# A change to a kernel

A Trainium2 kernel in raw Bass. Each change is traced through the code before it is run; then its result is given, and at the end why.

## The inputs

From the reference program:

~~~python
D_MODEL = 1024
BATCH = 1
SEQ = 128
DEPTH = 1
DEC_BATCH = 1
DEC_SEQ = 512
PAST_LEN = 256
GRID_W = 64
HEAD_DIM = 64
HEADS_A = 8
KV_HEADS_A = 2
GROUP_A = HEADS_A // KV_HEADS_A
HEADS_B = 4
VDIM_B = 2 * HEAD_DIM
WIDTH_A = HEADS_A * HEAD_DIM
WIDTH_B = HEADS_B * VDIM_B
N_EXPERTS = 16
EXPERT_DIM = 1024
CAPACITY_FACTOR = 2
Q_BLOCK = 128
ROPE_THETA = 10000.0
EPS = 1e-6
SPLIT_SIZES = (HEADS_A * HEAD_DIM, KV_HEADS_A * HEAD_DIM, KV_HEADS_A * HEAD_DIM,
               HEADS_B * 2 * HEAD_DIM, HEADS_B * 2 * HEAD_DIM, HEADS_B * VDIM_B,
               D_MODEL, D_MODEL)
IN_WIDTH = sum(SPLIT_SIZES)
kernel_name = 'hybrid_diffusion_gqa_diffattn_ecmoe_step'
~~~

The reference program's inputs, by name, type and shape:

~~~text
x_prompt: float32 [1, 128, 1024]
x_sample: float32 [1, 512, 1024]
cache_attn_k: float32 [1, 1, 256, 2, 64]
cache_attn_v: float32 [1, 1, 256, 2, 64]
cache_diff_k: float32 [1, 1, 256, 4, 2, 64]
cache_diff_v: float32 [1, 1, 256, 4, 128]
c: float32 [1, 1024]
c_ctx: float32 [1024]
w_mod: float32 [1, 1024, 6144]
b_mod: float32 [1, 6144]
g_attn_norm: float32 [1, 1024]
g_ffn_norm: float32 [1, 1024]
w_in: float32 [1, 1024, 4352]
g_q_norm: float32 [1, 64]
g_k_norm: float32 [1, 64]
lambda_q1: float32 [1, 4, 64]
lambda_k1: float32 [1, 4, 64]
lambda_q2: float32 [1, 4, 64]
lambda_k2: float32 [1, 4, 64]
g_diff_norm: float32 [1, 128]
w_branch_a: float32 [1, 512, 1024]
w_branch_b: float32 [1, 512, 1024]
w_out: float32 [1, 1024, 1024]
w_router: float32 [1, 1024, 16]
w_exp_gate: float32 [1, 16, 1024, 1024]
w_exp_up: float32 [1, 16, 1024, 1024]
w_exp_down: float32 [1, 16, 1024, 1024]
g_final: float32 [1024]
~~~

## The kernel

This version passes the check below. Parts that the changes do not touch are left out, as marked.

~~~python
from contextlib import ExitStack
import concourse.bass as bass
from concourse import mybir
F32 = mybir.dt.float32
F32R = mybir.dt.float32r
U32 = mybir.dt.uint32
ALU = mybir.AluOpType
ACT = mybir.ActivationFunctionType
AX = mybir.AxisListType
P = 128
D = 1024
KD = D // P
LAT, CTX = 512, 128
TOK = LAT + CTX
NT = TOK // P
NTL = LAT // P
PAST = 256
HD = 64
HA, KVA = 8, 2
HB = 4
# ... lines 21 to 30 left out
NW = 512
CH = 2048
HALF = CH // 2
NRAW, NHL = 4, 6
ESLOT = 20
SETS = 3
# ... lines 37 to 46 left out
FREED_BY = {"qa": "dve", "qb": "act", "kv": "dve", "kb": "act", "vb": "act"}
for _n in GN[5:]:
    FREED_BY[_n] = "act" if _n[0] == "g" else "dve"
def sets_of(n):
# ... lines 51 to 59 stand in the diff
    for _q in range(chunks_of(_j)):
        STREAM.append(("gemm", _j, _q))
        STREAM += [("mod", _n, _r) for _n, _r in MODS_AFTER.get((_j, _q), [])]
CHUNK = {_e: _n for _n, _e in enumerate(STREAM)}
FIRST = CHUNK["gemm", 0, 0]
PART1 = CHUNK["part", 1, 0]
LOADS = list(range(PART1)) + [FIRST] + list(range(PART1, FIRST)) + list(range(FIRST + 1, len(STREAM)))
def gemm_half(j, hh):
    return 2 * CHUNK["gemm", j, hh // 2] + hh % 2
def halves_of(j):
    return 2 * chunks_of(j)
DENSE_HALVES = 2 * len(STREAM)
HALVES_B = gemm_half(5, 0)
# ... lines 73 to 84 stand in the diff
MOD_TURNS = [e for e in TURN_LIST if e[0] != "merged"]
MOD_COUNT = {e: 5 + n for n, e in enumerate(MOD_TURNS)}
MODS_DONE = 4 + len(MOD_TURNS)
GC = 12 * EG
# ... lines 89 to 94 left out
for _n in range(1, NE - 1):
    EXPERT_BLOCKS += [("g", _n), ("d", _n - 1), ("u", _n)]
EXPERT_BLOCKS += [("d", NE - 2), ("g", NE - 1), ("u", NE - 1), ("d", NE - 1)]
FIRST_CHUNK = {b: 4 * n for n, b in enumerate(EXPERT_BLOCKS)}
# ... lines 99 to 101 left out
U_LAST = {m: max(s for s, u in enumerate(UNITS) if u[0] == m) for m in range(MAPS)}
LAG = 2
PREP = {m: max(-1, NT * (m // 2) - 4 + m % 2) for m in range(MAPS)}
QUERY_SLOTS = {PREP[m] for m in range(2, MAPS)}
PUS = [(p, t) for p in range(PAIRS) for t in range(NT)]
# ... lines 107 to 112 left out
for _i in range(-1, SLOTS):
# ... lines 114 to 119 left out
    if 0 <= _i - LAG < len(PUS):
        _p, _t = PUS[_i - LAG]
        P_PIECES[_i - LAG] = []
        _tiles = range((KTL if _t < NTL else 1) * (2 if _p < PLAIN else 1))
        for _o in range(0, len(_tiles), 4):
# ... lines 125 to 138 left out
T_ID, T_IOTA, T_SLAT, T_SCTX, T_EPS, T_NH, T_ONES = 0, 128, 192, 193, 194, 195, 196
T_KEPT = 200
T_SB, T_MEAN, T_COS, T_SIN = 202, 458, 586, 842
T_SELM, T_SELP = 1098, 1100
T_W = 1104
# ... lines 144 to 170 left out
def build(nc, x_prompt, x_sample, cache_attn_k, cache_attn_v, cache_diff_k, cache_diff_v, c, c_ctx,
          w_mod, b_mod, g_attn_norm, g_ffn_norm, w_in, g_q_norm, g_k_norm, lambda_q1, lambda_k1,
# ... lines 173 to 176 left out
    with ctx:
        def sb(name, shape, dt=F32):
            return ctx.enter_context(nc.sbuf_tensor(name, shape, dt))
        def sem(name):
            return ctx.enter_context(nc.semaphore(name))
        tab = sb("tab", [P, T_KEPT])
# ... lines 183 to 188 stand in the diff
        ss = sb("ss", [P, NT])
        rs = sb("rs", [P, NT])
        q_ss = sb("q_ss", [P, NT, HA])
        q_rs = sb("q_rs", [P, NT, HA])
        neg_max = sb("neg_max", [P, 8])
        row_sum = sb("row_sum", [P, 8])
        row_inv = sb("row_inv", [P, 8])
        lam = sb("lam", [P, 3 * HB])
        g_dif = sb("g_dif", [P, 1])
        aff_n = sb("aff_n", [P, NT, NE])
        gates = sb("gates", [P, EG, SETS])
        rows = sb("rows", [P, SETS, NE], U32)
        rows_t = sb("rows_t", [P, NE], U32)
        rows_c = sb("rows_c", [P, 1], U32)
        ss_l = sb("ss_l", [P, 10])
        base = nc.sbuf_base + (-nc.sbuf_base) % 32
        room = nc.sbuf_usable_end - base
        def at(name, offset, shape, dt=F32):
            size = 4
            for n in shape[1:]:
                size *= n
            assert offset + size <= room, (name, offset + size, room)
            return nc.alloc_sbuf_tensor_at(name, shape, dt, offset=base + offset)
        NCH = len(STREAM)
        ident = tab[:, T_ID:T_ID + P]
        eps = tab[:, T_EPS:T_EPS + 1]
        c_t = vec_t[:, 0:2 * KD].rearrange("p (v k) -> p k v", v=2)
        minus_half = tab[:, T_NH:T_NH + 1]
        one = tab[:, T_ONES:T_ONES + 1]
        RING = 151584
        w_hi = at("w_hi", RING, [P, NHL, HALF], F32R)
        raw = at("raw", RING + 24576, [P, NRAW, CH])
# ... lines 221 to 241 left out
        lam_w = at("lam_w", T0 + 8704, [P, 4, HB, HD])
        k_raw = at("k_raw", T0 + 20992, [P, 2, KMAPS, HD])
        k_cache = at("k_cache", 71680, [P, KMAPS, 2, HD])
        tab2 = at("tab2", T0 + 29184, [P, T_W - T_KEPT])
        probs = [at(f"probs{n}", o, [P, KTL * P]) for n, o in enumerate((0, 69120, 72192, 3072, T0 + 20992, T0 + 24064))]
# ... lines 247 to 257 left out
        mt_hi = at("mt_hi", 81920, [P, KD, TOK], F32R)
        mt_lo = at("mt_lo", 102400, [P, KD, TOK], F32R)
        sigs = [at("sig0", 112640, [P, NT, NW]), at("sig1", 122880, [P, NT, NW])]
        merges = [at("merged0", 92160, [P, NT, NW]), at("merged1", 133120, [P, NT, NW])]
# ... lines 262 to 271 stand in the diff
        x2_t = [at("x2_t0", 122880, [P, 4, TOK]), at("x2_t1", 103680, [P, 4, TOK])]
        squares2 = at("squares2", 117760, [P, D])
        aff_t = at("aff_t", 0, [NE, TOK])
        left = at("left", 2560, [NE, TOK])
# ... lines 276 to 310 left out
        x_l = at("x_l", 57344, [P, D])
        sq_l = at("sq_l", 81920, [P, D])
        g_fin = at("g_fin", 143360, [P, D])
# ... lines 314 to 319 left out
        x1_dram = nc.dram_tensor("x1_dram", [TOK, D], F32).ap()
        x2_dram = nc.dram_tensor("x2_dram", [TOK + CAPC, 4, QROW], F32).ap()
        mods_dram = nc.dram_tensor("mods_dram", [D, 4], F32).ap()
# ... lines 323 to 325 left out
        def bank(b, lo=0, hi=512, rows=slice(None)):
            return ps[rows, 512 * b + lo:512 * b + hi]
        s_actfn = sem("s_actfn"); s_vecfn = sem("s_vecfn"); s_vecturn = sem("s_vecturn"); s_modq = sem("s_modq"); s_tab = sem("s_tab"); s_tab2 = sem("s_tab2"); s_vec = sem("s_vec"); s_x = [sem(f"s_tokens{t}") for t in range(NT)]
        s_bc = sem("s_bc"); s_router = sem("s_router")
        s_raw = [sem(f"s_raw{n}") for n in range(NRAW)]
        s_slot = [sem(f"s_slot{n}") for n in range(ESLOT)]
# ... lines 332 to 338 stand in the diff
        s_qsq = sem("s_qsq"); s_qss = sem("s_qss"); s_qrs = sem("s_qrs"); s_vah = sem("s_vah")
        s_dve = sem("s_dve"); s_pool = sem("s_pool");
        s_qn = sem("s_qn"); s_kan = sem("s_kan"); s_ktr = sem("s_ktr"); s_kev = sem("s_kev")
        s_kc = sem("s_kc"); s_kpair = sem("s_kpair"); s_vc = sem("s_vc"); s_vac = sem("s_vac")
        s_qt = sem("s_qt")
        s_sc = sem("s_sc"); s_max = sem("s_max"); s_exp = sem("s_exp");
        s_nrm = sem("s_nrm"); s_c1 = sem("s_c1"); s_comb = sem("s_comb"); s_ptr = sem("s_ptr")
        s_ph = sem("s_ph"); s_pl = sem("s_pl"); s_pv = sem("s_pv"); s_oev = sem("s_oev");
        s_ysq = sem("s_ysq"); s_yms = sem("s_yms"); s_yn = sem("s_yn")
        s_yh = sem("s_yh"); s_yl = sem("s_yl")
        s_mrg = sem("s_mrg"); s_mtr = sem("s_mtr"); s_mth = sem("s_mth"); s_mtl = sem("s_mtl")
        s_graw = [sem(f"s_graw{n}") for n in range(4)]; s_gacc = sem("s_gacc"); s_gate2 = sem("s_gate2")
        s_gb = sem("s_gb"); s_xr = sem("s_xr")
        s_x1 = sem("s_x1"); s_rawf = sem("s_rawf"); s_x1out = sem("s_x1out"); s_ss2 = sem("s_ss2"); s_rs2 = sem("s_rs2")
        s_xf = sem("s_xf"); s_x2t = sem("s_x2t"); s_x0 = sem("s_x0")
        s_lgt = sem("s_lgt"); s_rt = sem("s_rt"); s_x2e = sem("s_x2e"); s_x2d = sem("s_x2d");
        s_affc = sem("s_affc")
        s_rowf = sem("s_rowf"); s_rowt = sem("s_rowt")
        s_quarter = sem("s_quarter"); s_affp = sem("s_affp"); s_x2out = sem("s_x2out")
        s_xgd = [sem("s_xgd0"), sem("s_xgd1")]; s_xgt = sem("s_xgt"); s_xe = sem("s_xe"); s_xe0 = sem("s_xe0"); s_xt0 = sem("s_xt0"); s_xg0 = [sem(f"s_xg0{v}") for v in range(SETS)]
        s_silu2 = sem("s_silu2"); s_hm = sem("s_hm"); s_ht2 = sem("s_ht2")
        s_front = sem("s_front"); s_xl2 = sem("s_xrows"); s_last = sem("s_last"); s_lss = sem("s_lss")
        s_lrs = sem("s_lrs"); s_lout = sem("s_lout")
        s_fss = sem("s_fss"); s_frs = sem("s_frs"); s_fy = sem("s_fy")
        s_out = sem("s_out"); s_kout = sem("s_kout"); s_htf = sem("s_htf"); s_kn = sem("s_kn")
        s_q2 = [sem("s_q2a"), sem("s_q2b")]; s_yme = sem("s_yme");
# ... lines 365 to 403 left out
        raw_count = [0] * NCH
# ... lines 405 to 422 left out
        def split_hi(act, h):
            if h % 2 == 0:
                if h // 2 == FIRST:
                    act.wait_ge(s_rawf, 16)
                else:
                    act.wait_ge(s_raw[(h // 2) % NRAW], raw_count[h // 2])
            n = SPLIT_OF[h]
            if n >= NHL:
                act.wait_ge(s_half, SPLITS[n - NHL] + 1)
            act.activation(w_hi[:, n % NHL, :], raw_half(raw, h), ACT.Copy).then_inc(s_hi, 1)
# ... lines 433 to 458 left out
        def query_part(dst, m, part):
            n = Q_PIECES[m][part]
            cols = slice(0, LAT) if part == 0 else slice(LAT, TOK)
            return dst[:, m % 4, cols], turn_bank(n, cols.stop - cols.start)
        def prob_buffer_free(eng, s):
            u = s - 6
            i = u // 2
            if PUS[i][0] < PLAIN:
                eng.wait_ge(s_ptr, P_PIECES[i][-1 if u % 2 else len(P_PIECES[i]) // 2] + 1)
            elif u % 2:
                eng.wait_ge(s_comb, i - PLAIN * NT + 1)
            else:
                eng.wait_ge(s_ptr, P_PIECES[i][-1] + 1)
        def product_bank(j, t):
            return (NT * j + t - (1 if j >= 5 else 0)) % NB6
        def wait_product(eng, j, t):
            if t < NT - 1:
                eng.wait_ge(s_acc, (NT - 1) * j + t + 1)
            else:
# ... lines 478 to 485 stand in the diff
            return ps[:, 512 * b:512 * (b + SETS)].rearrange("p (v n) -> p v n", v=SETS)[:, :, 0:256]
        def expert_rows(n, kind, q):
            w = {"g": w_exp_gate, "u": w_exp_up, "d": w_exp_down}[kind]
# ... lines 489 to 492 left out
        def _(sp):
            xs = x_sample[0].rearrange("(t p) d -> t p d", p=P)
            def gate_chunk(n):
                q = n % 2
                sp.dma_start(raw_gate[n].rearrange("p (k n) -> p k n", k=4), columns(w_mod[0], NW * (10 + n // 2), NW, 4 * q, 4))\
                  .then_inc(s_graw[n], 16)
            for n in LOADS:
                parts = chunks[n]
                if n == CHUNK["gemm", 14, 1]:
                    sp.wait_ge(s_half, gemm_half(11, 3) + 1)
                    for q in range(4):
                        gate_chunk(q)
                if n == HALVES_B // 2 + 3:
                    for m in range(MAPS):
# ... lines 507 to 509 left out
                        elif m > 1:
                            if m == 2:
                                sp.wait_ge(s_half, HALVES_B)
# ... lines 513 to 522 left out
                    sp.wait_ge(s_pv, len(BLOCKS))
                if n == FIRST:
                    (rows, src), = parts
                    sp.dma_start(raw_first.rearrange("p (k n) -> p k n", k=src.shape[1]), src).then_inc(s_rawf, 16)
# ... lines 527 to 533 stand in the diff
                        dst = raw[rows, n % NRAW, :].rearrange("p (k s n) -> p k s n", k=k, s=2)
                        for kk in range(k):
                            sp.dma_start(dst[:, kk, :, :], src[:, kk, :, :]).then_inc(s_raw[n % NRAW], 16)
                    else:
                        sp.dma_start(raw[rows, n % NRAW, :].rearrange("p (k n) -> p k n", k=k), src)\
                          .then_inc(s_raw[n % NRAW], 16)
                if n == 0:
                    sp.dma_start(tab[:, :], constants[:, 0:T_KEPT]).then_inc(s_tab, 16)
# ... lines 542 to 544 left out
            for kind, n in EXPERT_BLOCKS:
                for q in range(4):
                    c = FIRST_CHUNK[kind, n] + q
                    if c == 6:
                        for t in range(NT):
                            sp.wait_ge(s_x0, t + 1)
                            sp.dma_start(x1_dram[t * P:(t + 1) * P, 0:NW], x_r[:, t, 0:NW]).then_inc(s_x1out, 16)
                    if c >= ESLOT:
                        sp.wait_ge(s_half, DENSE_HALVES + c - ESLOT + 1)
                    elif c == 0:
                        sp.wait_ge(s_half, gemm_half(12, 1) + 1)
# ... lines 556 to 564 stand in the diff
                        sp.wait_ge(s_half, gemm_half(14, 1) + 1)
                    elif c == 10:
                        sp.wait_ge(s_half, DENSE_HALVES)
                    elif c == 13:
                        sp.wait_ge(s_lgt, 2)
                        for t in range(NT):
                            sp.wait_ge(s_x1, t + 1)
                            sp.dma_start(x1_dram[t * P:(t + 1) * P, NW:D], x_r[:, t, NW:D]).then_inc(s_x1out, 16)
                    elif c == 16:
# ... lines 574 to 578 left out
                        sp.wait_ge(s_post, MODS_DONE + 1)
# ... lines 580 to 602 left out
        def _(pe):
            def product(j, stat_hi, stat_lo, after_half=None, before_half=None, before_tile=None):
# ... lines 605 to 607 left out
                for hh in range(0 if j else 3, nh):
# ... lines 609 to 613 left out
                    if (j, hh) == (5, 0):
# ... lines 615 to 618 left out
                        first_gates(1, range(NT)).then_inc(s_half, 1)
                        after_half(0)
                        continue
                    for t in range(NT):
# ... lines 623 to 629 left out
                        for kk in range(per):
                            k = per * hh + kk
                            first, last = k == 0, k == kt - 1
                            tt = slice(t * P, (t + 1) * P)
                            pe.matmul(b, stat_hi(k, tt), hi[:, kk, :], start=first, stop=False)
                            pe.matmul(b, stat_hi(k, tt), lo[:, kk, :], start=False, stop=False)
# ... lines 636 to 659 stand in the diff
                for kk in range(2):
                    for f in range(2):
                        g, o = 2 * kk + f, kk * D + f * NW
                        mm = pe.matmul(bank(PART_BANKS[p], rows=slice(32 * g, 32 * g + 2)), c_t[:, 2 * q + kk, :],
                                       raw[:, chunk % NRAW, o:o + NW], start=(q == 0), stop=(q == KD // 2 - 1))
                mm.then_inc(s_half, 2)
            def part_turn(p):
                pe.wait_ge(s_row, 2 * p + 2)
                if p:
                    pe.wait_ge(s_mod, 2 * p)
                for i in range(4):
                    mm = pe.matmul(bank(6, 4 * i, 4 * i + 4), mod_row[:, p, i * P:(i + 1) * P],
                                   tab2[:, T_SELP - T_KEPT:T_SELP - T_KEPT + 4], start=True, stop=True)
                mm.then_inc(s_post, 2)
# ... lines 674 to 683 left out
            def turn(event):
                before = TURN_LIST.index(event) - 1
                if before < 0:
                    pe.wait_ge(s_yme, 2 * HB)
                elif TURN_LIST[before][0] == "merged":
                    pe.wait_ge(s_mtl, TURN_LIST[before][1] + 1)
                else:
                    pe.wait_ge(s_mod, MOD_COUNT[TURN_LIST[before]])
                n = event[1]
                if event[0] == "bias":
                    pe.wait_ge(s_rt, 4)
                    pe.matmul(bank(6, 0, 2 * KD * NE), ones_m[:, :], router_b[:, :, :, :].rearrange("p v k e -> p (v k e)"),
                              start=True, stop=True).then_inc(s_post, 1)
                    return
                if event[0] == "merged":
                    pe.wait_ge(s_mrg, n + 1)
                    for i in range(4):
                        mm = pe.transpose(bank(6, i * P, (i + 1) * P), merges[n // NT][:, n % NT, i * P:(i + 1) * P],
# ... lines 702 to 715 stand in the diff
            pe.transpose(bank(5, 0, 81), vec[:, :], ident[0:81, 0:81]).then_inc(s_vecturn, 1)
            pe.wait_ge(s_vecfn, 1)
            pe.wait_ge(s_dve, 2)
            def spin(n):
# ... lines 720 to 819 left out
            def scores(s):
# ... lines 821 to 828 left out
                if t < NTL:
                    for f in range(2):
                        rows = slice(HD * f, HD * f + HD)
                        mm = pe.matmul(bank(b + f, 0, KEY_PAIRS * P), q_t[rows, m % 4, tt], keys_t[rows, x, :],
                                       start=True, stop=True)
                else:
                    rows = slice(HD * (x % 2), HD * (x % 2) + HD)
# ... lines 836 to 852 left out
            def values(blk, kts):
                p, b = BLOCKS[blk]
                n = 2 * P if b < 2 else P
                if kts[0] in (0, KTL):
                    last = P_PIECES[BLK_END[blk]][-1]
                    pe.wait_ge(s_ph, pieces_before("act", last))
                    if pieces_before("dve", last):
                        pe.wait_ge(s_pl, pieces_before("dve", last))
                    if blk:
                        pe.wait_ge(s_oev, blk)
                for kt in kts:
                    flags = {"start": kt in (0, KTL), "stop": kt in (KTL - 1, KTL)}
                    if p < PLAIN:
                        for v in range(2):
                            rows = slice(v * HD, (v + 1) * HD)
                            mm = pe.matmul(bank(7, 0, n, rows), va_n[:, V_TILE[kt] if kt < KTL else kt, rows],
                                           p_t[:, b, v * KTL + kt, :] if b < 2 else p_ctx[:, v, :], **flags)
                    else:
                        h = p - PLAIN
                        mm = pe.matmul(bank(7, 0, n), vb_n[:, V_TILE[kt] if kt < KTL else kt, h * P:(h + 1) * P],
                                       p_t[:, b, kt, :] if b < 2 else p_ctx[:, 0, :], **flags)
                if kts[-1] in (KTL - 1, KTL):
                    mm.then_inc(s_pv, 1)
# ... lines 876 to 891 left out
            for i in range(SLOTS):
# ... lines 893 to 908 left out
                if i == len(PUS) - 1:
                    pe.wait_ge(s_exp, len(UNITS))
                    pe.wait_ge(s_lo, SPLIT_OF[gemm_half(5, 0)] + 1)
# ... lines 912 to 921 left out
            def head_mean(h):
                pe.wait_ge(s_ysq, h + 1)
                if h:
                    pe.wait_ge(s_yme, 2 * h)
# ... lines 926 to 928 left out
                mean = tab2[:, T_MEAN - T_KEPT:T_MEAN - T_KEPT + P]
# ... lines 930 to 932 left out
            def turn_rows(n):
# ... lines 934 to 939 left out
                elif n == NT:
                    pe.wait_ge(s_mod, MODS_DONE)
# ... lines 942 to 946 left out
                mm.then_inc(s_x2t, 1)
            def route(t):
                if t == NT - 1:
# ... lines 950 to 957 stand in the diff
                                   router_s[:, t // NTL, k, :], x2_t[k // 4][:, k % 4, t * P:(t + 1) * P], start=(k < 4), stop=(k >= 4))
                if t >= NTL - 1:
                    mm.then_inc(s_lgt, 1)
            for j in range(5, 15):
                name = GN[j]
                def before_tile(hh, t):
# ... lines 964 to 967 left out
                    if (j, hh, t) in TURNS:
                        turn(TURNS[j, hh, t])
# ... lines 970 to 975 left out
                elif name[0] == "w":
                    if j in (6, 8):
                        pe.wait_ge(s_yl, 4 if j == 6 else 8)
# ... lines 979 to 983 left out
            def gate_spread():
# ... lines 985 to 989 left out
                mm.then_inc(s_post, 1)
# ... lines 991 to 1086 left out
        def _(act):
# ... lines 1088 to 1107 left out
            for k in range(KD):
                if k % 4 == 0:
                    act.wait_ge(s_scale, k // 4 + 1)
                act.activation(ht[:, HT_HI[k], 0:LAT], x_t[:, k, 0:LAT], ACT.Identity, scale=scale1[:, k, 0:1],
                               bias=mod_t[:, k, 0:1])
# ... lines 1113 to 1337 left out
            for v in range(SETS):
                act.wait_ge(s_xt0, v + 1)
                for k in range(KD):
                    act.activation(xe[:, 0, v, k, :], xt[:, v, k, :], ACT.Identity, scale=mods_q[:, k, v // 2:v // 2 + 1],
                                   bias=mods_q[:, k, 2 + v // 2:3 + v // 2]).then_inc(s_xe0, 1)
# ... lines 1343 to 1346 left out
            def finish_rms(i):
# ... lines 1348 to 1353 left out
                act.activation(rs[:, t:t + 1], ss[:, t:t + 1], ACT.Sqrt, bias=eps, scale=1.0 / D).then_inc(s_frs, 1)
# ... lines 1355 to 1357 left out
            def latent_rms(v):
                act.wait_ge(s_vecturn, 3 + v)
                act.activation(ss_l[:, 4 + v:5 + v], bank(3, v, v + 1), ACT.Sqrt, bias=eps, scale=1.0 / D).then_inc(s_lss, 1)
# ... lines 1361 to 1369 left out
            act.activation(ss_l[con, 1:2], ss_l[con, 0:1], ACT.Sqrt, bias=eps[con, :], scale=1.0 / D).then_inc(s_lss, 1)
# ... lines 1371 to 1375 left out
        def _(dve):
            n_own = [0]
            def own(n=1):
                n_own[0] += n
                return n_own[0]
            for p in range(2):
                dve.memset(bank(PART_BANKS[p]), 0.0).then_inc(s_dve, 1)
            own(2)
# ... lines 1384 to 1389 stand in the diff
                dve.wait_ge(s_half, KD * p + KD)
                dve.tensor_copy(mod_row[:, p, :], bank(PART_BANKS[p])).then_inc(s_row, 2)
            def part_bias(p):
                dve.wait_ge(s_post, 2 * p + 2)
                dve.tensor_tensor(mod_t[:, 0:16, :].rearrange("p (s h i) v -> p s h i v", s=2, h=2)[:, :, p],
                                  bank(6, 0, 16).rearrange("p (i f v) -> p f i v", f=2, v=2),
                                  vec_t[:, 32:48].rearrange("p (s h i) -> p s h i", s=2, h=2)[:, :, p].unsqueeze(3)
                                  .broadcast_to([P, 2, 4, 2]), ALU.add).then_inc(s_mod, 2)
            def part_scale(p):
                dve.wait_ge(s_mod, 2 * p + 2)
                k = slice(4 * p, 4 * p + 4)
                dve.scalar_tensor_tensor(scale1[:, k, :], mod_t[:, 8 + 4 * p:12 + 4 * p, :], 1.0,
                                         vec_t[:, 16 + 4 * p:20 + 4 * p].unsqueeze(2).broadcast_to([P, 4, 2]),
                                         ALU.add, ALU.mult).then_inc(s_scale, 1)
            def add_bias(j, count):
                dve.wait_ge(s_post, count)
                dve.tensor_tensor(mod_t[:, 4 * j:4 * j + 4, :], bank(6, 0, 8).rearrange("p (i v) -> p i v", v=2),
                                  vec_t[:, 32 + 4 * j:36 + 4 * j].unsqueeze(2).broadcast_to([P, 4, 2]), ALU.add)\
                   .then_inc(s_mod, 1)
            def scale_of(scale, k0, g):
                dve.scalar_tensor_tensor(scale[:, :, :], mod_t[:, k0:k0 + KD, :], 1.0,
                                         vec_t[:, g:g + KD].unsqueeze(2).broadcast_to([P, KD, 2]), ALU.add, ALU.mult)\
                   .then_inc(s_scale, 1)
            def over_rms_of_token(t):
                dve.wait_ge(s_rs, t + 1)
                dve.tensor_scalar(x_n[:, t, :], x_n[:, t, :], rs[:, t:t + 1], None, ALU.mult).then_inc(s_xn, 1)
# ... lines 1416 to 1429 left out
            for k in range(KD):
# ... lines 1431 to 1434 left out
                if k % 4 == 0:
                    dve.wait_ge(s_scale, k // 4 + 1)
                tmp = h_tmp[k % 2]
                dve.tensor_scalar(tmp[:, 0:LAT], x_t[:, k, 0:LAT], scale1[:, k, 0:1], mod_t[:, k, 0:1],
                                  ALU.mult, ALU.add).then_inc(s_htf, 1)
                dve.tensor_scalar(tmp[:, LAT:TOK], x_t[:, k, LAT:TOK], scale1[:, k, 1:2], mod_t[:, k, 1:2],
                                  ALU.mult, ALU.add).then_inc(s_htf, 1)
# ... lines 1442 to 1535 left out
            def normalise(i):
# ... lines 1537 to 1540 left out
                if p < PLAIN:
                    dve.tensor_scalar(a, a, row_inv[:, o:o + 1], None, ALU.mult).then_inc(s_nrm, 1)
                    dve.tensor_scalar(b, b, row_inv[:, o + 1:o + 2], None, ALU.mult).then_inc(s_nrm, 1)
                else:
# ... lines 1545 to 1548 left out
                    dve.scalar_tensor_tensor(a, a, row_inv[:, o:o + 1], b, ALU.mult, ALU.subtract).then_inc(s_comb, 1)
# ... lines 1550 to 1574 left out
            def head_lo(i):
                dve.wait_ge(s_yh, i + 1)
                dve.tensor_tensor(yt_lo[:, i, :], y_t[:, i, :], yt_hi[:, i, :].bitcast(F32), ALU.subtract)\
                   .then_inc(s_yl, 1)
            def scale_head(h):
                dve.wait_ge(s_yme, 2 * h + 2)
                dve.reciprocal(y_rms[:, h % 2, :], y_rms[:, h % 2, :]).then_inc(s_dve, 1)
                dve.wait_ge(s_dve, own())
                dve.scalar_tensor_tensor(y_t[:, 4 + h, :], y_t[:, 4 + h, :], g_dif[:, 0:1], y_rms[:, h % 2, :],
                                         ALU.mult, ALU.mult).then_inc(s_yn, 1)
# ... lines 1585 to 1590 left out
            head_lo(4)
            scale_head(2)
            split_lo(dve, HALVES_B + 5)
            scale_head(3)
# ... lines 1595 to 1600 stand in the diff
            def half_ahead(n):
                if n < DENSE_SPLITS:
                    split_lo(dve, SPLITS[n])
            def branch_of(j, t):
                sig, merged = sigs[j // 9], merges[j // 9]
                wait_product(dve, j, t)
                b = bank(product_bank(j, t))
                if GN[j][1] == "a":
                    dve.tensor_tensor(merged[:, t, :], b, sig[:, t, :], ALU.mult).then_inc(s_free_d, 1)
                else:
                    dve.tensor_tensor(sig[:, t, :], b, sig[:, t, :], ALU.mult).then_inc(s_free_d, 1)
                    dve.wait_ge(s_free_d, freed_before("dve", NT * j + t))
                    dve.tensor_tensor(merged[:, t, :], merged[:, t, :], sig[:, t, :], ALU.add).then_inc(s_mrg, 1)
            def residual_of(j, t):
                cols = slice((j - 13) * NW, (j - 12) * NW)
                if t == 0:
                    dve.wait_ge(s_xr, 32)
                    dve.wait_ge(s_mod, MOD_COUNT["spread", j - 9, 1])
                wait_product(dve, j, t)
                dve.tensor_tensor(out_tmp[:, t % 2, :], bank(product_bank(j, t)), gate1[:, t // NTL, cols],
                                  ALU.mult).then_inc(s_free_d, 1)
# ... lines 1622 to 1633 stand in the diff
                    dve.wait_ge(s_post, count)
                    dve.tensor_reduce(bias_r[:, :, :], bank(6, 0, 2 * KD * NE).rearrange("p (v k e) -> p v e k", v=2, e=NE),
                                      AX.X, ALU.add).then_inc(s_mod, 1)
                    dve.wait_ge(s_mod, count)
                    dve.tensor_reduce(sum_q[:, :], ident.rearrange("p (q r) -> p r q", q=4)[:, 0:NE, :], AX.X, ALU.add)\
# ... lines 1639 to 1643 left out
                if event[0] == "turn":
                    add_bias(n, count)
                    if n == 9:
                        dve.wait_ge(s_mod, count)
                        scale_of(scale2, 32, 24)
                        dve.wait_ge(s_scale, 3)
                    return
                v, cols = event[2], slice((n % 2) * NW, (n % 2 + 1) * NW)
                dve.wait_ge(s_post, count)
                row = gate1[:, v, cols]
                dve.wait_ge(s_gb, 32)
                dve.tensor_tensor(row, row, bank(6), ALU.add).then_inc(s_mod, 1)
            def gate_step(n, g):
# ... lines 1657 to 1659 left out
                for v in range(2):
                    step = 8 * n + 2 * g + v
                    acc, w, c = gate_acc[:, n // 2, v, :], raw_gate[n][:, g * NW:(g + 1) * NW], c_t[:, k, v:v + 1]
                    if k == 0:
                        dve.tensor_scalar(acc, w, c, None, ALU.mult).then_inc(s_gacc, 1)
                    else:
                        dve.wait_ge(s_gacc, step - 1)
                        dve.scalar_tensor_tensor(acc, w, c, acc, ALU.mult, ALU.add).then_inc(s_gacc, 1)
            for i in range(5, 8):
                head_lo(i)
            for j in range(6, 15):
                for hh in range(halves_of(j)):
# ... lines 1672 to 1677 stand in the diff
                        elif event:
                            turned_row(event)
                        if t == (2, 0)[hh % 2] and (j, hh) != (14, 3):
                            half_ahead(SPLIT_OF[gemm_half(j, hh)] + 2)
                        if hh == halves_of(j) - 1 and GN[j][0] == "w":
# ... lines 1683 to 1692 stand in the diff
            dve.wait_ge(s_x2t, 2 * NT)
            dve.tensor_copy(x2_t[1][:, :, NTL * P:TOK], bank(row_bank(2 * NT - 1)).rearrange("p (k c) -> p k c", c=P))\
               .then_inc(s_x2d, 1)
            dve.tensor_scalar(ids_f[:, 2, CAPC:], tab[0:NE, T_IOTA:T_IOTA + CAPC], TOK - 1.0, None, ALU.add).then_inc(s_dve, 1)
# ... lines 1697 to 1702 left out
            dve.tensor_tensor(soft[:, :, :], logits, rs[:, :].unsqueeze(2).broadcast_to([P, NT, NE]), ALU.mult)\
               .then_inc(s_dve, 1)
            dve.wait_ge(s_dve, own())
            dve.tensor_tensor(soft[:, :, :], soft[:, :, :], bias_n[:, :, :], ALU.add).then_inc(s_dve, 1)
# ... lines 1707 to 1713 left out
            dve.tensor_reduce(soft_s[:, 1, :], soft[:, :, :], AX.X, ALU.add).then_inc(s_dve, 1)
# ... lines 1715 to 1717 left out
            dve.tensor_tensor(aff_n[:, :, 0:NE], soft[:, :, :], over_experts(2), ALU.mult).then_inc(s_vecfn, 1)
# ... lines 1719 to 1729 left out
            def positions(cols):
# ... lines 1731 to 1736 left out
                dve.tensor_tensor(chosen[:, cols], count[:, cols], chosen[:, cols], ALU.mult).then_inc(s_dve, 1)
# ... lines 1738 to 1883 left out
        def _(pool):
            n_own = [0]
            def own(n=1):
                n_own[0] += n
                return n_own[0]
# ... lines 1889 to 1891 left out
            def load_key_cache(n):
                rows = slice(n * P, (n + 1) * P)
# ... lines 1894 to 1896 left out
            def one_over_rms(dst, sums, count_of, semaphore):
                pool.tensor_scalar(dst, sums, 1.0 / count_of, EPS, ALU.mult, ALU.add).then_inc(s_pool, 1)
                pool.wait_ge(s_pool, own())
# ... lines 1900 to 1907 left out
            pool.wait_ge(s_raw[second_half % NRAW], raw_count[second_half])
# ... lines 1909 to 1913 left out
            pool.dma_start(g_qk[:, 0, :], g_q_norm.to_broadcast([P, HD])).then_inc(s_bc, 16)
            pool.dma_start(g_qk[:, 1, :], g_k_norm.to_broadcast([P, HD])).then_inc(s_bc, 16)
# ... lines 1916 to 1926 left out
            def rope_own(x, heads, t):
                for step in rope(pool, x, heads, t, rope_p):
                    step.then_inc(s_pool, 1)
                    pool.wait_ge(s_pool, own())
            def gain_own(x, heads, which):
                gain(pool, x, heads, which).then_inc(s_pool, 1)
                pool.wait_ge(s_pool, own())
# ... lines 1934 to 1944 left out
            pool.dma_start(new_attn_k[0, 0], k_ctx[:, 0:KVA, :]).then_inc(s_kout, 16)
            pool.dma_start(new_diff_k[0, 0].rearrange("p h i d -> p (h i d)"),
                           k_ctx[:, KVA:, :].rearrange("p m d -> p (m d)")).then_inc(s_kout, 16)
            pool.dma_start(new_attn_v[0, 0].rearrange("p h d -> p (h d)"), va_n[:, 2 + NTL, :]).then_inc(s_out, 16)
# ... lines 1949 to 1957 stand in the diff
            pool.iota(quarter[:, :, :], [[1, 4], [0, 32]], base=0, channel_multiplier=0,
                      allow_small_or_imprecise_dtypes=True).then_inc(s_quarter, 1)
            pool.dma_start(router[:, :, :], w_router[0].rearrange("(k p) e -> p k e", p=P)).then_inc(s_router, 16)
            pool.memset(ones_m[:, :], 1.0).then_inc(s_pool, 1)
            pool.memset(router_s[:, :, :, :], 0.0).then_inc(s_pool, 1)
            pool.wait_ge(s_pool, own(2))
            pool.wait_ge(s_router, 16)
            pool.wait_ge(s_scale, 3)
            for v in range(2):
                pool.tensor_tensor(router_s[:, v, :, 0:NE], router[:, :, :],
                                   scale2[:, :, v:v + 1].broadcast_to([P, KD, NE]), ALU.mult).then_inc(s_rt, 1)
                pool.tensor_tensor(router_b[:, v, :, :], router[:, :, :],
                                   mod_t[:, 24:24 + KD, v:v + 1].broadcast_to([P, KD, NE]), ALU.mult).then_inc(s_rt, 1)
# ... lines 1971 to 1977 left out
            pool.tensor_tensor(ss[:, :], ss_half[:, 0, :], ss_half[:, 1, :], ALU.add).then_inc(s_pool, 1)
            pool.wait_ge(s_pool, own())
# ... lines 1980 to 1985 left out
            for q in range(4):
                pool.wait_ge(s_x1, NT)
                pool.dma_start(bias_q[32 * q:32 * q + 32, :], b_mod[:, 5 * D + 256 * q:5 * D + 256 * q + 256].to_broadcast([32, 256]))\
                    .then_inc(s_gb, 16)
            def fetch(n):
                if n >= 2:
                    pool.wait_ge(s_xgt, n - 1)
                for v in range(SETS):
                    if n == 0:
                        pool.wait_ge(s_rows, v + 1)
                    elif n == 2 and v == 0:
                        pool.wait_ge(s_half, done("g", 0))
                    elif n == 2:
                        pool.wait_ge(s_half, done("u", 0) if v == 1 else done("g", 1))
                    elif n >= 3 and v:
                        pool.wait_ge(s_half, done("g", n - 2) if v == 1 else done("d", n - 3))
# ... lines 2002 to 2050 left out
def kernel(**inputs):
# ... lines 2052 to 2057 left out
    for name in _INS:
        a = _np.ascontiguousarray(inputs[name])
        arrays[f"in_{name}_dram"] = a
        args.append(nc.dram_tensor(f"in_{name}_dram", a.shape, _mybir.dt.from_np(a.dtype), kind="ExternalInput").ap())
    a = table_of_constants()
    arrays["in_constants_dram"] = a
    args.append(nc.dram_tensor("in_constants_dram", a.shape, _mybir.dt.float32, kind="ExternalInput").ap())
    for i, shape in enumerate(_OUTS):
        args.append(nc.dram_tensor(f"out_{i}_dram", shape, _mybir.dt.float32, kind="ExternalOutput").ap())
# ... lines 2067 to 2069 left out
~~~

## The check

Each version is built for the chip and then run in the instruction-level simulator with its race detector on. The run must end, and the outputs must be finite and agree with the reference within bounds. A version can fail by a data race, a semaphore race, a deadlock, NaN or inf, wrong values, a read of memory that it has not written, or a refusal by the build. The simulator fills memory that was never written with NaN and refuses most reads of bytes that still belong to an earlier tile.

## Change 1, to the kernel above

~~~diff
--- before.py
+++ after.py
@@ -51,9 +51,9 @@
     return (2, 0, 1) if n == NE - 1 else (0, 2, 1)
 def chunks_of(j):
     return GEMMS[j][1] * GEMMS[j][2] // CH
-MODS_AFTER = {(6, 0): [(4, 0), (4, 1)], (7, 0): [(5, 0)], (7, 1): [(5, 1)], (8, 0): [(6, 0)], (9, 0): [(6, 1)],
-              (9, 1): [(7, 0)], (10, 0): [(7, 1)], (11, 0): [(8, 0), (8, 1)], (11, 1): [(9, 0)], (12, 0): [(9, 1)],
-              }
+MODS_AFTER = {(6, 0): [(6, 0)], (7, 0): [(6, 1)], (7, 1): [(7, 0)], (8, 0): [(7, 1)], (9, 0): [(8, 0)], (9, 1): [(8, 1)],
+              (10, 0): [(9, 0)], (11, 0): [(9, 1)], (11, 1): [(4, 0)], (12, 0): [(4, 1)], (13, 0): [(5, 0)], (13, 1): [(5, 1)]}
+MOD_CHUNKS = [_e for _l in MODS_AFTER.values() for _e in _l]
 STREAM = [("part", p, q) for p in range(2) for q in range(KD // 2)] + \
          [("gemm", j, q) for j in range(6) for q in range(chunks_of(j))]
 for _j in range(6, 15):
@@ -73,12 +73,17 @@
 SPLITS = [h for h in range(DENSE_HALVES) if STREAM[h // 2][0] == "gemm"]
 SPLIT_OF = {h: n for n, h in enumerate(SPLITS)}
 DENSE_SPLITS = len(SPLITS)
-TURNS = {(9, 1, 0): ("merged", 0), (9, 1, 2): ("merged", 1), (9, 1, 4): ("merged", 2), (9, 2, 1): ("merged", 3),
-         (9, 2, 3): ("merged", 4), (10, 0, 2): ("turn", 6), (11, 0, 2): ("turn", 7), (12, 0, 2): ("turn", 8),
-         (12, 0, 4): ("spread", 4, 0), (12, 1, 1): ("spread", 4, 1), (12, 1, 3): ("spread", 5, 0),
-         (13, 0, 0): ("spread", 5, 1), (13, 0, 2): ("turn", 9), (13, 0, 3): ("merged", 5), (13, 0, 4): ("merged", 6),
-         (13, 1, 0): ("merged", 7), (13, 1, 1): ("merged", 8), (13, 1, 3): ("merged", 9),
-         (14, 1, 2): ("bias", 0)}
+TURNS = {(7, 3, 3): ("turn", 6), (9, 1, 0): ("merged", 0), (9, 1, 2): ("merged", 1), (9, 1, 4): ("merged", 2),
+         (9, 2, 1): ("merged", 3), (9, 2, 3): ("merged", 4), (9, 2, 4): ("turn", 7), (11, 0, 3): ("turn", 8),
+         (12, 0, 2): ("turn", 9), (13, 0, 3): ("merged", 5), (13, 0, 4): ("merged", 6), (13, 1, 0): ("merged", 7),
+         (13, 1, 1): ("merged", 8), (13, 1, 3): ("merged", 9), (13, 2, 1): ("spread", 4, 0), (13, 2, 3): ("spread", 4, 1),
+         (14, 0, 2): ("spread", 5, 0), (14, 0, 4): ("spread", 5, 1), (14, 1, 2): ("bias", 0)}
+POSITIONS = [(_j, _h, _t) for _j in range(6, 15) for _h in range(2 * chunks_of(_j)) for _t in range(NT)]
+MOD_STEPS = {}
+for (_j, _q), _l in MODS_AFTER.items():
+    _o = POSITIONS.index((_j, 2 * _q, 2))
+    for _i, _s in enumerate((_n, _r, _g) for _n, _r in _l for _g in range(4)):
+        MOD_STEPS.setdefault(POSITIONS[_o + 2 * _i], []).append(_s)
 TURN_LIST = list(TURNS.values())
 GATE_AT = [(14, _h, _t) for _h in range(3) for _t in range(NT)] + [(14, 3, 0)]
 GATE_STEPS = {_p: (_s // 4, _s % 4) for _s, _p in enumerate(GATE_AT)}
@@ -183,6 +188,7 @@
         mod_t = sb("mod_t", [P, 6 * KD, 2])
         scale1 = sb("scale1", [P, KD, 2])
         scale2 = sb("scale2", [P, KD, 2])
+        c_s = sb("c_s", [P, KD, 2])
         mods_q = sb("mods_q", [P, KD, 4])
         vec_t = sb("vec_t", [P, 81])
         g_qk = sb("g_qk", [P, 2, HD])
@@ -262,10 +268,11 @@
         gate1 = at("gate1", 0, [P, 2, D])
         raw_gate = [at("raw_gate0", 32768, [P, CH]), at("raw_gate1", 16384, [P, CH]), at("raw_gate2", 24576, [P, CH]),
                     at("raw_gate3", 8192, [P, CH])]
-        mod_keep = at("mod_keep", 143360, [P, 2, NW])
+        mod_acc = [at("mod_acc0", 143360, [P, 2, NW]), at("mod_acc1", 112640, [P, 2, NW]), at("mod_acc2", 116736, [P, 2, NW]),
+                   at("mod_acc3", 122880, [P, 2, NW])]
+        mod_tmp = [at("mod_tmp0", 133120, [P, NW]), at("mod_tmp1", 120832, [P, NW]), at("mod_tmp2", 126976, [P, NW])]
         gate_acc = at("gate_acc", 143360, [P, 2, 2, NW])
         ones32 = at("ones32", 208928, [P, 32])
-        mod_row2 = at("mod_row2", 112640, [P, 2, NW])
         x_r = at("x_r", 40960, [P, NT, D])
         out_tmp = at("out_tmp", 61440, [P, 2, NW])
         xn_p = at("xn_p", 81920, [P, NT, 4, QROW])
@@ -332,7 +339,7 @@
         s_rows = sem("s_rows"); s_yg = sem("s_yg"); s_scat = sem("s_scat"); s_gfin = sem("s_gfin"); s_yout = sem("s_yout"); s_cout = sem("s_cout")
         s_hi = sem("s_hi"); s_lo = sem("s_lo"); s_half = sem("s_half")
         s_xta = sem("s_xta"); s_xtd = sem("s_xtd")
-        s_row = sem("s_row"); s_post = sem("s_post"); s_mod = sem("s_mod"); s_scale = sem("s_scale")
+        s_row = sem("s_row"); s_modd = sem("s_modd"); s_modp = sem("s_modp"); s_post = sem("s_post"); s_mod = sem("s_mod"); s_scale = sem("s_scale")
         s_ss = sem("s_ss"); s_rs = sem("s_rs"); s_xn = sem("s_xn"); s_xt = sem("s_xt")
         s_hth = sem("s_hth"); s_htl = sem("s_htl"); s_spill = sem("s_spill"); s_refill = sem("s_refill")
         s_acc = sem("s_acc"); s_free_d = sem("s_free_d"); s_free_a = sem("s_free_a")
@@ -478,8 +485,14 @@
                 eng.wait_ge(s_half, gemm_half(j, halves_of(j) - 1) + 1)
         def row_bank(n):
             return 2 if n < NT or (n - NT) % 2 else 6
-        def row_of(n):
-            return (mod_keep if n in (4, 5, 9, 10, 11) else mod_row2)[:, {4: 0, 5: 1, 6: 0, 7: 1, 8: 0, 9: 0, 10: 1, 11: 0}[n], :]
+        def acc_of(n):
+            return mod_acc[{6: 0, 7: 0, 8: 1, 9: 2, 4: 0, 5: 3}[n]]
+        def acc_free(eng, n):
+            user = {7: 6, 4: 7}.get(n)
+            if user:
+                eng.wait_ge(s_post, MOD_COUNT["turn", user])
+        def mod_done(n):
+            return 4 * (MOD_CHUNKS.index((n, 1)) + 1)
         def freed_before(owner, q):
             return sum(1 for r in range(q + 1) if FREED_BY[GN[r // NT]] == owner)
         def set_banks(b):
@@ -527,7 +540,12 @@
                     continue
                 if n >= NRAW:
                     last_use = n - NRAW if n - NRAW != FIRST else n - 2 * NRAW
-                    sp.wait_ge(s_half, 2 * last_use + 2)
+                    if STREAM[last_use][0] == "mod":
+                        use = 4 * (MOD_CHUNKS.index(STREAM[last_use][1:]) + 1)
+                        sp.wait_ge(s_modd, use)
+                        sp.wait_ge(s_modp, use)
+                    else:
+                        sp.wait_ge(s_half, 2 * last_use + 2)
                 for rows, src in parts:
                     k = src.shape[1]
                     if STREAM[n][0] == "part":
@@ -556,9 +574,10 @@
                     elif c == 1:
                         sp.wait_ge(s_mtr, 2 * NT)
                     elif c == 2:
-                        sp.wait_ge(s_half, gemm_half(13, 1) + 1)
+                        sp.wait_ge(s_half, gemm_half(13, 3) + 1)
                     elif c == 3:
-                        sp.wait_ge(s_half, gemm_half(13, 3) + 1)
+                        sp.wait_ge(s_modd, mod_done(5))
+                        sp.wait_ge(s_modp, mod_done(5))
                     elif c in (5, 6, 9, 12):
                         sp.wait_ge(s_gacc, 8 * ((5, 6, 9, 12).index(c) + 1))
                     elif c == 7:
@@ -636,24 +655,9 @@
                             mm = pe.matmul(b, stat_lo(k, tt), hi[:, kk, :], start=False, stop=last)
                         if hh == nh - 1 and t < NT - 1:
                             mm.then_inc(s_acc, 1)
-                    mm.then_inc(s_half, 1)
+                    mm.then_inc(s_half, 1 + 2 * len(MODS_AFTER.get((j, hh // 2), []) if hh % 2 else []))
                     if after_half:
                         after_half(hh)
-                    if hh % 2 == 1:
-                        for m, q in MODS_AFTER.get((j, hh // 2), []):
-                            mod_chunk(m, q)
-            def mod_chunk(n, q):
-                if q == 0:
-                    pe.wait_ge(s_row, n)
-                    if n == 4:
-                        pe.wait_ge(s_yme, 2 * HB)
-                chunk = CHUNK["mod", n, q]
-                pe.wait_ge(s_raw[chunk % NRAW], raw_count[chunk])
-                for g in range(4):
-                    k = 4 * q + g
-                    mm = pe.matmul(bank(7, rows=slice(32 * g, 32 * g + 2)), c_t[:, k, :],
-                                   raw[:, chunk % NRAW, g * NW:(g + 1) * NW], start=(q == 0), stop=(q == 1))
-                mm.then_inc(s_half, 2)
             def part_chunk(p, q):
                 chunk = CHUNK["part", p, q]
                 pe.wait_ge(s_raw[chunk % NRAW], raw_count[chunk])
@@ -702,14 +706,17 @@
                                           ident)
                     mm.then_inc(s_mtr, 1)
                     return
-                pe.wait_ge(s_row, n + 1)
+                o = T_MEAN - T_KEPT
                 if event[0] == "turn":
+                    pe.wait_ge(s_modd, mod_done(n))
+                    pe.wait_ge(s_modp, mod_done(n))
                     for i in range(4):
-                        mm = pe.matmul(bank(6, 2 * i, 2 * i + 2), row_of(n)[:, i * P:(i + 1) * P],
-                                       tab2[:, T_SELM - T_KEPT:T_SELM - T_KEPT + 2], start=True, stop=True)
+                        for v in range(2):
+                            mm = pe.matmul(bank(6, 2 * i + v, 2 * i + v + 1), acc_of(n)[:, v, i * P:(i + 1) * P],
+                                           tab2[:, o:o + 1], start=True, stop=True)
                 else:
-                    o = T_SB - T_KEPT + event[2] * P
-                    mm = pe.matmul(bank(6), tab2[:, o:o + P], row_of(n), start=True, stop=True)
+                    pe.wait_ge(s_modp if event[2] else s_modd, mod_done(n))
+                    mm = pe.matmul(bank(6), tab2[:, o:o + P], acc_of(n)[:, event[2], :], start=True, stop=True)
                 mm.then_inc(s_post, 1)
             pe.wait_ge(s_tab, 16)
             pe.wait_ge(s_actfn, 1)
@@ -950,8 +957,6 @@
                     pe.wait_ge(s_x2d, 1)
                 else:
                     pe.wait_ge(s_x2e, NT + t + 1)
-                if t == 0:
-                    pe.wait_ge(s_row, 10)
                 for k in range(KD):
                     q = 32 * (k % 4)
                     mm = pe.matmul(bank(7, t * P, (t + 1) * P, slice(q, q + 32)) if t < NTL else bank(5, 0, P, slice(q, q + 32)),
@@ -1384,6 +1389,8 @@
             dve.wait_ge(s_vecturn, 1)
             dve.tensor_copy(vec_t[:, :], bank(5, 0, 81)).then_inc(s_vecfn, 1)
             dve.wait_ge(s_vecfn, 1)
+            dve.tensor_scalar(c_s[:, :, :], c_t, float(P), None, ALU.mult).then_inc(s_dve, 1)
+            own()
             dve.tensor_scalar(g_dif[:, :], vec_t[:, 80:81], 1.0 - LAM_INIT, None, ALU.mult).then_inc(s_dve, 1)
             own()
             def copy_row(p):
@@ -1595,6 +1602,8 @@
             def merged_lo(n):
                 nh, t = n // NT, n % NT
                 dve.wait_ge(s_mth, n + 1)
+                if n == NT:
+                    dve.wait_ge(s_modp, mod_done(4))
                 o = (slice(None), slice(4 * nh, 4 * nh + 4), slice(t * P, (t + 1) * P))
                 dve.tensor_tensor(mt_lo[o], bank(6).rearrange("p (k c) -> p k c", c=P),
                                   mt_hi[o].bitcast(F32), ALU.subtract).then_inc(s_mtl, 1)
@@ -1622,12 +1631,18 @@
                 dve.wait_ge(s_free_d, freed_before("dve", NT * j + t))
                 dve.tensor_tensor(x_r[:, t, cols], x_r[:, t, cols], out_tmp[:, t % 2, :], ALU.add)\
                    .then_inc(s_x1 if j == 14 else s_x0, 1)
-            def keep_row(n):
-                dve.wait_ge(s_half, 2 * CHUNK["mod", n, 1] + 2)
-                user = {8: ("turn", 6), 9: ("spread", 4, 1)}.get(n)
-                if user:
-                    dve.wait_ge(s_post, MOD_COUNT[user])
-                dve.tensor_copy(row_of(n), bank(7)).then_inc(s_row, 1)
+            def mod_step(n, q, g):
+                k = 4 * q + g
+                chunk = CHUNK["mod", n, q]
+                if g == 0:
+                    dve.wait_ge(s_raw[chunk % NRAW], raw_count[chunk])
+                w, c, acc = raw[:, chunk % NRAW, g * NW:(g + 1) * NW], c_s[:, k, 0:1], acc_of(n)[:, 0, :]
+                if k == 0:
+                    acc_free(dve, n)
+                    dve.tensor_scalar(acc, w, c, None, ALU.mult).then_inc(s_modd, 1)
+                else:
+                    dve.wait_ge(s_modd, 4 * MOD_CHUNKS.index((n, q)) + g)
+                    dve.scalar_tensor_tensor(acc, w, c, acc, ALU.mult, ALU.add).then_inc(s_modd, 1)
             def turned_row(event):
                 n, count = event[1], MOD_COUNT[event]
                 if event[0] == "bias":
@@ -1672,6 +1687,8 @@
                     for t in range(NT):
                         if (j, hh, t) in GATE_STEPS:
                             gate_step(*GATE_STEPS[j, hh, t])
+                        for step in MOD_STEPS.get((j, hh, t), []):
+                            mod_step(*step)
                         event = TURNS.get((j, hh, t))
                         if event and event[0] == "merged":
                             merged_lo(event[1])
@@ -1683,10 +1700,6 @@
                             branch_of(j, t)
                         if hh == halves_of(j) - 1 and j >= 13:
                             residual_of(j, t)
-                    if hh % 2 == 1:
-                        for m, q in MODS_AFTER.get((j, hh // 2), []):
-                            if q == 1:
-                                keep_row(m)
                 if j == 13:
                     dve.wait_ge(s_x0, NT)
             e16 = slice(0, NE)
@@ -1949,9 +1962,32 @@
             pool.wait_ge(s_free_a, 3 * NT)
             pool.dma_start(new_diff_v[0, 0].rearrange("p h d -> p (h d)"), vb_n[:, 2 + NTL, :]).then_inc(s_out, 16)
             pool.wait_ge(s_kout, 32)
-            pool.wait_ge(s_half, gemm_half(11, 3) + 1)
-            for v in range(2):
-                pool.dma_start(gate1[:, v, :], b_mod[:, 2 * D:3 * D].to_broadcast([P, D])).then_inc(s_gb, 16)
+            def mod_chunk(n, q):
+                chunk = CHUNK["mod", n, q]
+                acc, tmp = acc_of(n)[:, 1, :], mod_tmp[{6: 0, 7: 0, 5: 2}.get(n, 1)][:, :]
+                if q == 0:
+                    acc_free(pool, n)
+                    if n == 6:
+                        pool.wait_ge(s_yl, 8)
+                    if n in (8, 5):
+                        pool.wait_ge(s_mrg, NT if n == 8 else 2 * NT)
+                pool.wait_ge(s_raw[chunk % NRAW], raw_count[chunk])
+                for g in range(4):
+                    k = 4 * q + g
+                    w, c = raw[:, chunk % NRAW, g * NW:(g + 1) * NW], c_s[:, k, 1:2]
+                    if k == 0:
+                        pool.tensor_scalar(acc, w, c, one, ALU.mult, ALU.mult).then_inc(s_modp, 1)
+                    else:
+                        pool.wait_ge(s_modp, 4 * MOD_CHUNKS.index((n, q)) + g)
+                        pool.tensor_scalar(tmp, w, c, one, ALU.mult, ALU.mult).then_inc(s_pool, 1)
+                        pool.wait_ge(s_pool, own())
+                        pool.tensor_tensor(acc, acc, tmp, ALU.add).then_inc(s_modp, 1)
+            for n, q in MOD_CHUNKS:
+                if (n, q) == (5, 0):
+                    pool.wait_ge(s_half, gemm_half(11, 3) + 1)
+                    for v in range(2):
+                        pool.dma_start(gate1[:, v, :], b_mod[:, 2 * D:3 * D].to_broadcast([P, D])).then_inc(s_gb, 16)
+                mod_chunk(n, q)
             pool.wait_ge(s_half, gemm_half(12, 1) + 1)
             pool.dma_start(x_r[:, 0:NTL, :], x_sample[0].rearrange("(t p) d -> p t d", p=P)).then_inc(s_xr, 16)
             pool.dma_start(x_r[:, NTL, :], x_prompt[0]).then_inc(s_xr, 16)
~~~

### Trace

1. The diff, in order.
- `MODS_AFTER`: one mod chunk after each dense chunk, order 6,7,8,9,4,5; `MOD_CHUNKS` lists twelve.
- `TURNS` rescheduled; `MOD_STEPS` places DVE steps.
- New `c_s`; new `mod_acc0..3`, `mod_tmp0..2`; `mod_keep`, `mod_row2` dropped.
- New semaphores `s_modd`, `s_modp`.
- Helpers `acc_of`, `acc_free`, `mod_done`.
- SP: release of mod slots; waits at c==2 and c==3.
- PE: `mod_chunk` and bank 7 use removed; `s_half` increment enlarged; `turn` reads accumulators through T_MEAN; route's `s_row` wait dropped.
- DVE: `c_s` write, `merged_lo` wait, `mod_step`, `keep_row` removed.
- Pool: `mod_chunk` loop around the gate1 DMAs.

2. Does `s_half` still count two per stream chunk? Chunks: j=6 has 1, 7 has 2, 8 has 1, 9 has 2, 10 has 1, 11 has 2, 12 has 1, 13 and 14 have 2. The tail of STREAM, counted from gemm(6,0) as +0, alternates: mod60 +1, gemm70 +2, mod61 +3, gemm71 +4, mod70 +5, ... gemm131 +22, mod51 +23, gemm140 +24, gemm141 +25. `mm.then_inc(s_half, 1 + 2 * len(...))` on an odd half gives 2·chunk+2 plus 2 for the following mod chunk. After gemm(14,1) the count is 2·len(STREAM) = DENSE_HALVES. A gemm release wait `2 * last_use + 2` is met when that chunk ends. It agrees.

3. Ring release. The slot for mod chunk index m is reused after `s_modd` and `s_modp` reach 4·(m+1). Loading mod70 (+5) waits for mod60: value 4 on both. DVE and Pool each increment four times per chunk, in list order, and each is the last reader of its lane. `s_raw` cannot be incremented again before both are done, so `raw_count` waits are met by one set of increments. There were 12 mod chunks before and are 12 now, so slot residues stay. The last four chunks are now gemm131, mod51, gemm140, gemm141, where they were 130, 131, 140, 141. The edits at c==2 (to gemm 13,3) and c==3 (to `mod_done(5)` = 48) follow exactly that shift, assuming those slots lie over the ring; their addresses are left out.

4. Deadlock: DVE at (7,2,2) runs step (7,0,0) and waits in `acc_free` for `s_post` ≥ MOD_COUNT["turn",6] = 5. PE performs turn 6 only at (7,3,3), later. Can PE get there while DVE stands? The low half of (7,3) is split at (7,1,0) through `half_ahead(SPLIT_OF + 2)`, and its raw chunk is +4. Product 7 took its banks in half 0. Turn 6 needs `s_modd` and `s_modp` ≥ 8: DVE's eighth step is at (7,1,3), Pool's needs only chunk +3. PE therefore arrives, and DVE resumes.

5. Other turns against steps. Turn 7 at (9,2,4) needs 16, reached by DVE at (8,1,3). Turn 8 at (11,0,3) needs 24, reached at (9,3,3). Turn 9 at (12,0,2) needs 32, reached at (11,1,3). Spread 4 at (13,2,1) needs 40, from (12,1,3); spread 5 at (14,0,2) needs 48, from (13,3,3). All precede. TURN_LIST without merges is turn 6,7,8,9, four spreads, bias: counts 5 to 13, in the order in which both engines meet them.

6. Does Pool starve the residual? x_r is fetched after all mod chunks, and `residual_of(13,0)` at (13,3,0) waits `s_xr` 32. Pool's chunk (5,1) needs raw +23, released by mod41 (DVE at (12,1,3)), plus `s_mrg` 10 and gemm(11,3); nothing from DVE's (13,3). Spread 4's `s_gb` 32 comes from the DMAs issued before chunk (5,0). `merged_lo(5)` at (13,0,3) waits `s_modp` 40, which needs chunk +19 only. No cycle appears.

7. Memory overlaps, in bytes.
- acc0 143360–147456 serves 6, 7, 4. Reuse by 7 and 4 waits for turn 6 and turn 7. gate_acc's first half begins there at (14,0,0), after DVE has waited for spread 4,1 at (13,2,3).
- tmp0 133120–135168 is merged1's tile 0; first written after `s_yl` 8. DVE writes merged1 in j=10, after its turn 7 wait, which follows `s_modp` 16.
- acc1, acc2, tmp1 fill 112640–122880, which is sig0 exactly. DVE's own `s_free_d` waits in j=8 cover its reads of the sig0 tiles that it overwrites; Pool waits `s_mrg` NT.
- mt_lo's second half is 112640–122880 too. Turns 8 and 9 are read before merged 5, and tmp1's last user, chunk (4,1), is closed by `if n == NT: dve.wait_ge(s_modp, mod_done(4))`.
- squares2 117760–121856 reaches into acc2 and tmp1; those are dead after (13,0,3). Its first ACT write is left out.
- acc3 and tmp2 lie in sig1; Pool waits `s_mrg` 2·NT, and x2_t0 comes after spread 5.

8. tab2 is now read until (14,0,4), where the last read was at (13,0,2). Who overwrites it? T0 is left out. If tab2 (3616 bytes) ends at RING, it starts at 147968, inside gate_acc's second half 147456–151552. That half is first written by gate step 8, n=2, at (14,1,3), after DVE waited for spread 5,1. That placement is consistent, but not shown.

9. Arithmetic. `c_s` is 128·c; T_MEAN, presumably 1/128 as the head mean of 128 rows, sums partitions and undoes the factor. Turn writes column 2i+v with acc v as stationary and one moving column; `add_bias` reads "(i v)", which matches. Each start flag clears bits in bank 6, not data, as the Trainium skill's PSUM page states, so eight separate columns survive. Spread uses the full mean matrix, giving every partition the sum.

10. `c_s` before use. DVE writes it with `s_dve`; `own()` advances, and `scale_head` waits the full count before j=6. Pool's first read follows `s_yl` 8, which DVE increments after that. PE's `s_dve` 2 is still met by the two memsets alone, since the `c_s` write waits for PE's vec transpose and is a third increment.

11. Hazards within Pool. The GPSIMD page warns that consecutive Pool instructions are no barrier between cores. Here lanes stay on their own partitions, and waits on `s_pool` and `s_modp` stand between tmp write, add, and the next tmp write. Operands are SBUF fp32 with [P,1] scalars of one dtype: legal. DVE waits `s_modd` before each accumulation.

12. Bank 7 loses its mod users; route's dropped `s_row` 10 guarded only `keep_row`'s read. Bank 6 is now used at (7,3,3); `before < 0` waits `s_yme` 8, after the head means.

13. Space. Small tensors, padded to 32 with EG taken as 16: 3744 before, 3808 with the 64 bytes of `c_s`. Highest printed placement is ones32 at 208928+128 = 209056. Sum 212864 against about 212992 from the SBUF page. On that count it is close to the limit, and EG and the base offset are unseen.

14. No fault was found on the printed lines. The riskiest new access is Pool's tmp1 write over sig0 and the later mt_lo half; the `s_mrg` wait opens it and the `mod_done(4)` wait closes it. Remaining doubt: space, tab2's lifetime and hidden slot addresses. The forecast is a pass.

Verdict before the run: it passes the check (chance of passing: 79 in 100).

### Result

The version passed the check.

## Why change 1 passed

A near version failed with a data race:

~~~text
RaceCondition: Single-core race (core 0)
WRITE(raw_50) without proper synchronization with prior op READ(raw_lo_51) which is PE instruction #2316, but this WRITE is only synchronized with PE instructions through #2288. The current op is SDMA packets on HWDGE queue of SP (qSPDynamicHW) engines 0,1,2,3,4,5,6,7,8,9,10,11,12,13,14,15 (#100 on engine 0).
Prior Instruction I-3721 :  PE Matmult out=[dt.float32@ps_set+1024:[[4096, 128], [1, 512]]] in=[dt.float32r@raw_lo_51_set+2048:[[8192, 128], [1, 512]], dt.float32r@mt_hi_93_set+3072:[[5120, 128], [1, 128]]] start_tensor_calc=False stop_tensor_calc=False tile_size=(128, 128) tile_position=(0, 0) 
[cut]
~~~

From that version to this one:

~~~diff
--- before.py
+++ after.py
@@ -575,7 +575,8 @@
                         sp.wait_ge(s_mtr, 2 * NT)
                     elif c == 2:
-                        sp.wait_ge(s_half, gemm_half(13, 1) + 1)
+                        sp.wait_ge(s_half, gemm_half(13, 3) + 1)
                     elif c == 3:
-                        sp.wait_ge(s_half, gemm_half(13, 3) + 1)
+                        sp.wait_ge(s_modd, mod_done(5))
+                        sp.wait_ge(s_modp, mod_done(5))
                     elif c in (5, 6, 9, 12):
                         sp.wait_ge(s_gacc, 8 * ((5, 6, 9, 12).index(c) + 1))
~~~

The change moves a mod chunk behind gemm(13,1), so the last four stream chunks become gemm(13,1), mod(5,1), gemm(14,0), gemm(14,1), where they were gemm(13,0), gemm(13,1), gemm(14,0), gemm(14,1). The expert loads at `c == 2` and `c == 3` reuse the ring slots of the first two, so each must wait for the new last reader.

The near version kept `sp.wait_ge(s_half, gemm_half(13, 1) + 1)` at `c == 2`, which is met when gemm(13,0) ends. Its message names an SP DMA write against a PE read of `raw_lo_51_set+2048`, and with CH = 2048 that is slot 1. The stationary `mt_hi_93_set+3072` gives k = 4, t = 4, so hh = 2. PE #2316 is 28 after #2288: 24 matmuls of tiles 0 to 3, the two spreads at (13,2,1) and (13,2,3), and the first two matmuls of tile 4. This is in the last tile of half (13,2), before that half ends.

`gemm_half(13, 3) + 1` covers that read. At `c == 3`, waiting for `mod_done(5)` = 48 on both `s_modd` and `s_modp` covers the DVE and Pool readers of mod(5,1); that race alone was not run. The rule comes from the code and the message: a slot's refill waits for its last reader. Before the change the old waits named exactly those readers.

On a chip. No chip run of this version is shown, and a pass in the simulator leaves that open.

The trace in hindsight. Step 3 decided it: it recounted the last four chunks and showed that both edited waits follow the shift. It rested on left-out slot addresses ("assuming those slots lie over the ring"); the near run's message confirms this for `c == 2`, at slot 1.

Step 1 is false in "one mod chunk after each dense chunk": of the 14 chunks of j = 6 to 14, twelve have one, and gemm(14,0) and gemm(14,1) have none.

The pass settles for the simulator the doubts of step 8 (tab2's guessed place), step 9 (T_MEAN presumed 1/128), step 13 (whether the space suffices) and step 7 (the left-out ACT write to squares2).

To carry over. When a change reorders chunks in a ring whose slots later tiles reuse, recount which chunk is last in each slot and check that every hard-coded reuse wait names that chunk's readers, on the engine that now reads it.
